# A change to a kernel

A Trainium2 kernel in Tile for eight cores. Each change is traced through the code before it is run; then its result is given, and at the end why.

## The inputs

From the reference program:

~~~python
D_MODEL = 1024
BATCH = 1
SEQ = 256
DEPTH = 1
POOL_WIDTH = D_MODEL // 2
POOL_WINDOWS = (2, 4, 8, 16)
N_POOL_GROUPS = 4
POOL_GROUP = POOL_WIDTH // N_POOL_GROUPS
HEAD_DIM = 64
N_Q_HEADS = (D_MODEL // 2) // HEAD_DIM
N_KV_HEADS = N_Q_HEADS // 4
Q_PER_KV = N_Q_HEADS // N_KV_HEADS
ATTN_WIDTH = N_Q_HEADS * HEAD_DIM
KV_WIDTH = N_KV_HEADS * HEAD_DIM
WINDOW = 128
BLOCK = 128
N_BUCKETS = 32
MAX_DISTANCE = 128
N_EXPERTS = 32
TOP_K = 4
D_FF = D_MODEL
SWIGLU_LIMIT = 7.0
SWIGLU_ALPHA = 1.702
RMS_EPS = 1e-5
IN_WIDTH = POOL_WIDTH + ATTN_WIDTH + 2 * KV_WIDTH + 2 * D_MODEL
SPLITS = (POOL_WIDTH,
          POOL_WIDTH + ATTN_WIDTH,
          POOL_WIDTH + ATTN_WIDTH + KV_WIDTH,
          POOL_WIDTH + ATTN_WIDTH + 2 * KV_WIDTH,
          POOL_WIDTH + ATTN_WIDTH + 2 * KV_WIDTH + D_MODEL)
kernel_name = "hybrid_pool_swa_sink_moe"
_drawn_inputs = setup_float32
def setup_float32(seed: int = 0) -> dict:
    key = jax.random.key(0)
    ks = jax.random.split(key, 20)
    f32 = jnp.float32
    n = lambda k, shape, s: jax.random.normal(k, shape, f32) * s
    return {
        "x": n(ks[0], (BATCH, SEQ, D_MODEL), 1.0),
        "norm1_g": 1.0 + n(ks[1], (DEPTH, D_MODEL), 0.02),
        "w_in": n(ks[2], (DEPTH, D_MODEL, IN_WIDTH), D_MODEL ** -0.5),
        "pool_w": n(ks[3], (DEPTH, N_POOL_GROUPS, POOL_GROUP, POOL_GROUP), POOL_GROUP ** -0.5),
        "pool_scale": 1.0 + n(ks[4], (DEPTH, POOL_WIDTH), 0.02),
        "w_pool_proj": n(ks[5], (DEPTH, POOL_WIDTH, D_MODEL), POOL_WIDTH ** -0.5),
        "sinks": n(ks[6], (DEPTH, N_Q_HEADS), 1.0),
        "w_attn_proj": n(ks[7], (DEPTH, ATTN_WIDTH, D_MODEL), ATTN_WIDTH ** -0.5),
        "w_out": n(ks[8], (DEPTH, D_MODEL, D_MODEL), D_MODEL ** -0.5),
        "norm2_g": 1.0 + n(ks[9], (DEPTH, D_MODEL), 0.02),
        "w_router": n(ks[10], (DEPTH, D_MODEL, N_EXPERTS), D_MODEL ** -0.5),
        "b_router": n(ks[11], (DEPTH, N_EXPERTS), 0.01),
        "w_up": n(ks[12], (DEPTH, N_EXPERTS, D_MODEL, 2 * D_FF), D_MODEL ** -0.5),
        "b_up": n(ks[13], (DEPTH, N_EXPERTS, 2 * D_FF), 0.01),
        "w_down": n(ks[14], (DEPTH, N_EXPERTS, D_FF, D_MODEL), D_FF ** -0.5),
        "b_down": n(ks[15], (DEPTH, N_EXPERTS, D_MODEL), 0.01),
        "rel_bias": n(ks[16], (N_BUCKETS, N_Q_HEADS), 0.5),
        "final_g": 1.0 + n(ks[17], (D_MODEL,), 0.02),
    }
def setup_float32(seed=0):
    import zlib
    import numpy as np
    out = dict(_drawn_inputs(seed))
    spreads = {}
    factors = {'sinks': 2.829, 'b_up': 8.0, 'b_down': 8.0, 'final_g': 2.871}
    for name, (base, spread) in spreads.items():
        noise = np.random.default_rng([zlib.crc32(name.encode()), seed]).standard_normal(out[name].shape)
        drawn = base * np.exp(spread * noise) if base else spread * noise
        out[name] = __import__('jax').numpy.asarray(drawn.astype(out[name].dtype))
    for name, factor in factors.items():
        out[name] = (out[name] * factor).astype(out[name].dtype)
    return out
def setup_inputs():
    return {k: jnp.asarray(v).astype(jnp.bfloat16) for k, v in setup_float32(0).items()}
~~~

## The kernel

This version passes the check below. Lines that stand in the diff are not repeated here, as marked.

~~~python
import math
import numpy as np
import ml_dtypes
from concourse import mybir, bass
G8 = [list(range(8))]
C = ("core_a", "core_b", "hbm")
AF = mybir.ActivationFunctionType
OP = mybir.AluOpType
BF = mybir.dt.bfloat16
F32 = mybir.dt.float32
AX = mybir.AxisListType
def input_shard_spec():
    return {
        "w_up": (None, C, None, None),
        "w_down": (None, C, None, None),
        "b_up": (None, C, None),
        "b_down": (None, C, None),
        "w_attn_proj": (None, None, C),
        "w_pool_proj": (None, None, C),
        "w_out": (None, C, None),
    }
def t5_bucket(dist):
    d = np.maximum(dist, 1).astype(np.float32)
    large = 16 + (np.log(d / 16) / math.log(128 / 16) * 16).astype(np.int32)
# ... lines 25 to 36 stand in the diff
            onehot[t5_bucket(np.array([255 - i]))[0], i] = 1.0
        else:
            onehot[32, i] = 1.0
    band = np.zeros((4, 256, 256), np.float32)
    for g, w in enumerate((2, 4, 8, 16)):
        for s in range(256):
            lo = max(0, s - w + 1)
# ... lines 44 to 54 stand in the diff
    x = ins["x"][0]
    w_in = ins["w_in"][0]
    out = outs[0][0]
# ... lines 58 to 67 stand in the diff
    warm = st([128, 1], F32, "warm")
    nc.gpsimd.memset(warm[:], 0.0)
    nc.scalar.activation(warm[:], warm[:], AF.Exp)
# ... lines 71 to 78 stand in the diff
    nc.sync.dma_start(out=wA[:, :, 0:64], in_=wv[:, :, bass.ds(pid * 64 + 512, 64)])
# ... lines 80 to 87 stand in the diff
    nc.sync.dma_start(out=rb[:], in_=ins["rel_bias"][:, bass.ds(pid, 1)])
    BB = st([128, 386], BF, "BB")
    sk1 = st([128, 1], BF, "sk1")
# ... lines 91 to 103 stand in the diff
    wd_d = ins["w_down"][0]
    wu, wd = [], []
    stream = []
    def piece(out_, in_):
        d = nc.sync.dma_start(out=out_, in_=in_)
        if len(stream) >= 4:
            tc.add_manual_dep(d.ins, stream[-4].ins.name, mybir.DependencyInfo(mybir.DependencyClass.Sync, mybir.DependencyReason.DATA), reason="throttle")
        stream.append(d)
    def extra(n):
# ... lines 113 to 119 stand in the diff
            nc.sync.dma_start(out=pw[:], in_=ins["pool_w"][0].rearrange("g (p k) d -> (g p) k d", k=4))
        if n == 4:
            nc.sync.dma_start(out=wpp[:], in_=ins["w_pool_proj"][0].rearrange("(g d) f -> d g f", d=128))
        if n == 5:
# ... lines 124 to 136 stand in the diff
            for k in range(4):
# ... lines 138 to 147 stand in the diff
            if e < 3:
                for q in range(2):
                    piece(t[:, 2 * k + q, :], wdv[:, 2 * k + q, :])
# ... lines 151 to 170 stand in the diff
    bp = bank([128, 384])
    nc.tensor.matmul(bp[:], rbw[:], oh[:], start=True, stop=True)
    vrow = st([128, 384], BF, "vrow")
    nc.vector.tensor_copy(vrow[:], bp[:])
    nc.scalar.dma_start(out=skew[:, :], in_=vrow[:])
    sk = skew[:, :].flatten()[127 : 127 + 128 * 383].rearrange("(p w) -> p w", w=383)
    nc.scalar.dma_start(out=BB[:, 129:385], in_=sk[:, 0:256])
    nc.gpsimd.tensor_copy(BB[:, 128:129], sk1[:])
    nc.gpsimd.tensor_copy(BB[:, 385:386], sk1[:])
    nc.gpsimd.tensor_copy(BB[:, 0:128], BB[:, 257:385])
    ssq = st([128, 2], F32, "ssq")
# ... lines 182 to 187 stand in the diff
        nc.gpsimd.tensor_tensor(rs1[:, b : b + 1], rs1[:, b : b + 1], mhalf[:], OP.pow)
        nc.vector.tensor_scalar(xn[:, b, :], xs[:, b, :], rs1[:, b : b + 1], None, OP.mult)
# ... lines 190 to 196 stand in the diff
        for j in range(8):
            nc.tensor.matmul(qp[:, i, :], wA[:, j, i * 64 : i * 64 + 64], hT[:, j, :], start=(j == 0), stop=(j == 7))
    nc.vector.tensor_scalar(qk[:, 0, :], qp[:, 0, :], 0.125, None, OP.mult)
    nc.scalar.copy(qk[:, 1, :], qp[:, 1, :])
    vu = st([128, 2, 128], BF, "vu")
    vp = bank([128, 2, 128])
    for b in range(2):
        for j in range(8):
            nc.tensor.matmul(vp[:, b, :], hT[:, j, b * 128 : (b + 1) * 128], wA[:, j, 128:256], start=(j == 0), stop=(j == 7))
    nc.scalar.copy(vu[:], vp[:])
    sp = bank([128, 386])
    nc.tensor.matmul(sp[:], ident, BB[:], start=True, stop=False, skip_group_check=True)
    nc.tensor.matmul(sp[:, 0:128], qk[:, 0, 0:128], qk[:, 1, 0:128], start=False, stop=True, skip_group_check=True)
    nc.tensor.matmul(sp[:, 129:385], qk[:, 0, 128:256], qk[:, 1, :], start=False, stop=True, skip_group_check=True)
    nmx = st([128, 2], F32, "nmx")
    nc.vector.tensor_reduce(nmx[:, 0:1], sp[:, 0:129], AX.X, OP.max, negate=True)
    nc.vector.tensor_reduce(nmx[:, 1:2], sp[:, 129:386], AX.X, OP.max, negate=True)
    pe = st([128, 386], BF, "pe")
    den = st([128, 2], F32, "den")
    nc.scalar.activation(pe[:, 0:129], sp[:, 0:129], AF.Exp, bias=nmx[:, 0:1], accum_out=den[:, 0:1])
    nc.scalar.activation(pe[:, 129:386], sp[:, 129:386], AF.Exp, bias=nmx[:, 1:2], accum_out=den[:, 1:2])
    rden = st([128, 2], F32, "rden")
    nc.vector.reciprocal(rden[:], den[:])
    pn = st([128, 3, 128], BF, "pn")
    nc.vector.tensor_scalar(pn[:, 0, :], pe[:, 0:128], rden[:, 0:1], None, OP.mult)
    nc.vector.tensor_scalar(pn[:, 1:3, :].rearrange("p a b -> p (a b)"), pe[:, 129:385], rden[:, 1:2], None, OP.mult)
    tp = bank([128, 3, 128], BF)
    for i in range(3):
        nc.tensor.transpose(tp[:, i, :], pn[:, i, :], ident)
    pT = st([128, 3, 128], BF, "pT")
    nc.vector.tensor_copy(pT[:], tp[:])
    az = bank([128, 256])
    for b in range(2):
        nc.tensor.matmul(az[64:128, :], vu[:, b, 64:128], band[:, b, :], start=(b == 0), stop=(b == 1), skip_group_check=True)
    nc.tensor.matmul(az[0:64, 0:128], vu[:, 0, 0:64], pT[:, 0, :], start=True, stop=True, skip_group_check=True)
    nc.tensor.matmul(az[0:64, 128:256], vu[:, 0, 0:64], pT[:, 1, :], start=True, stop=False, skip_group_check=True)
    nc.tensor.matmul(az[0:64, 128:256], vu[:, 1, 0:64], pT[:, 2, :], start=False, stop=True, skip_group_check=True)
    azs = st([128, 256], BF, "azs")
    nc.vector.tensor_copy(azs[:], az[:])
    G1 = st([128, 8, 256], BF, "G1")
    def exchange(stream, dst, src, **kw):
        with tc.collective(replica_groups=G8, shared_outs=[dst], sems=1, stream=stream) as cc:
            (r,) = cc.sems
            inc = cc.remote_dma_broadcast_einops(dst, src, remote_sem=r, **kw)
            cc.wait_inc(r, inc, acquire=[dst])
    exchange("s0", G1[:], azs[:], repeat="R p f -> S p R f")
    th = st([128, 2, 256], F32, "th")
    gp = bank([128, 2, 256])
    for i in range(2):
        for j in range(8):
            nc.tensor.matmul(gp[:, i, :], wG[:, j, i * 128 : i * 128 + 128], hT[:, j, :], start=(j == 0), stop=(j == 7))
    nc.scalar.activation(th[:], gp[:], AF.Tanh, scale=0.5)
    tp = bank([128, 4, 128], BF)
    for k in range(4):
# ... lines 251 to 257 stand in the diff
        for k in range(4):
            c = 4 * h + k
            nc.tensor.matmul(mp[64:128, k, :], pwT[:, c * 16 : c * 16 + 16, :].rearrange("d p k -> d (p k)"), wpp[:, c // 2, :], start=True, stop=True)
        nc.scalar.copy(M[64:128, 4 * h : 4 * h + 4, :], mp[64:128])
    ya = bank([128, 256])
    yp = bank([128, 256])
    for c in range(8):
        nc.tensor.matmul(ya[:], wap[:, c, :], G1[0:64, c, :], start=(c == 0), stop=(c == 7))
        nc.tensor.matmul(yp[:], M[64:128, c, :], G1[64:128, c, :], start=(c == 0), stop=(c == 7))
    m1 = st([128, 256], F32, "m1")
    m2 = st([128, 256], F32, "m2")
    mx = st([128, 256], BF, "mx")
# ... lines 270 to 291 stand in the diff
            nc.tensor.matmul(acc[:], ident, dst[:, r, :], start=False, stop=(r == 7))
        return acc
    def norm_scale(acc, name):
        sq = st([128, 256], BF, name + "_sq")
# ... lines 296 to 302 stand in the diff
        return r
    R1 = st([128, 8, 256], BF, "R1")
    acc = reduce_scatter(wpart, R1, xo[:], ident)
    x2 = st([128, 256], F32, "x2")
# ... lines 307 to 317 stand in the diff
    for k in range(2):
        nc.tensor.transpose(tpf[:, k, :], h2[:, k * 128 : (k + 1) * 128], identf[:])
    h2T = st([128, 2, 128], F32, "h2T")
# ... lines 321 to 327 stand in the diff
    nc.vector.max(top[:], lg[:])
    ntop = st([32, 1], F32, "ntop")
    nc.vector.tensor_scalar(ntop[:], top[:, 0:1], -1.0, None, OP.mult)
    ex = st([32, 32], F32, "ex")
    nc.scalar.activation(ex[:], lg[:], AF.Exp, bias=ntop[:])
    gs = st([32, 32], F32, "gs")
    gsum = st([32, 1], F32, "gsum")
    nc.vector.scalar_tensor_tensor(gs[:], lg[:], top[:, 3:4], ex[:], OP.is_ge, OP.mult, accum_out=gsum[:])
    grc = st([32, 1], F32, "grc")
    nc.vector.reciprocal(grc[:], gsum[:])
# ... lines 338 to 344 stand in the diff
    for a in range(2):
        nc.tensor.matmul(pp[:, a, :], (strict if a == 0 else incl), m[:, 0, :], start=True, stop=False)
# ... lines 347 to 352 stand in the diff
    for e in range(4):
        for a in range(2):
            nc.vector.tensor_scalar(P[:, e, a, :], iota1[:, 0:64], pos[:, a, e : e + 1], None, OP.is_equal)
# ... lines 356 to 460 stand in the diff
~~~

## The check

Each version is built for the chip and then run in the instruction-level simulator with its race detector on. The run must end, and the outputs must be finite and agree with the reference within bounds. A version can fail by a data race, a semaphore race, a deadlock, NaN or inf, wrong values, a read of memory that it has not written, or a refusal by the build. The simulator fills memory that was never written with NaN and refuses most reads of bytes that still belong to an earlier tile. Tile gives a tile its slot at its first write; tiles of one tag take their slots in the order in which the code first writes them, while other ready work may be reordered; a deadlock over slots is found when the kernel is built.

## Change 1, to the kernel above

~~~diff
--- before.py
+++ after.py
@@ -25,12 +25,6 @@
     large = np.minimum(large, 31)
     return np.where(dist < 16, dist, large).astype(np.int32)
 def constants():
-    eye = np.eye(128, dtype=np.float32)
-    iota1 = np.tile(np.concatenate([np.arange(1, 65), np.arange(1, 65)]).astype(np.float32), (128, 1))
-    strict = np.triu(np.ones((128, 128), np.float32), 1)
-    incl = np.triu(np.ones((128, 128), np.float32), 0)
-    quad = np.kron(np.eye(32, dtype=np.float32), np.ones((4, 4), np.float32))
-    main = np.concatenate([eye, iota1, strict, incl, quad], 1)
     onehot = np.zeros((33, 384), np.float32)
     for i in range(384):
         if 128 <= i <= 255:
@@ -44,11 +38,10 @@
             band[g, lo : s + 1, s] = 1.0 / min(s + 1, w)
             band[g, s, s] -= 1.0
     b = ml_dtypes.bfloat16
-    return main.astype(b), onehot.astype(b), band.astype(b)
+    return onehot.astype(b), band.astype(b)
 def kernel(tc, ins, outs):
     nc = tc.nc
-    main_np, onehot_np, band_np = constants()
-    c_main = nc.inline_tensor(main_np, name="c_main")
+    onehot_np, band_np = constants()
     c_onehot = nc.inline_tensor(onehot_np, name="c_onehot")
     c_band = nc.inline_tensor(band_np, name="c_band")
     skew = nc.dram_tensor("skew_rows", [128, 384], BF)
@@ -58,10 +51,13 @@
     sb = tc.alloc_tile_pool(name="sb", bufs=1)
     wpool = tc.alloc_tile_pool(name="wp", bufs=8)
     wk = tc.alloc_tile_pool(name="wk", bufs=2)
-    ps = tc.alloc_tile_pool(name="ps", bufs=8, space=bass.MemoryType.PSUM)
+    ps = tc.alloc_tile_pool(name="ps", bufs=4, space=bass.MemoryType.PSUM)
+    tags = ["bk", "acc"]
     def bank(shape, dt=F32):
-        return ps.tile(shape, dt, name="bk", tag="bk")
-    share = {"xs": "b0", "O": "b0", "xn": "b1", "part": "b1", "R1": "b1", "hT": "b7", "bu": "b7", "wap": "b8", "bd": "b8", "G1": "b2", "R2": "b2", "wpart": "b3", "full": "b3", "wA": "b4", "Y": "b4", "wG": "b5", "t2": "b5", "th": "b6", "S": "b6"}
+        t = tags[0]
+        tags.append(tags.pop(0))
+        return ps.tile(shape, dt, name="bk", tag=t)
+    share = {"xs": "b0", "partA": "b0", "fin": "b0", "wpart": "b0", "xn": "b1", "R1": "b1", "fullA": "b1", "hT": "b7", "bu": "b7", "wap": "b8", "bd": "b8", "G1": "b2", "R2A": "b2", "wA": "b4", "Y": "b4", "wG": "b5", "t2": "b5", "th": "b6", "S": "b6", "wo": "b9", "R2B": "b9", "fullB": "b10", "M": "b10", "m1": "c1", "x3A": "c1", "m2": "c2", "partB": "c2", "qk": "c3", "h2": "c3", "pwT": "c4", "P": "c4", "pw": "c5", "h2T": "c5", "wpp": "c6", "wrf": "c6", "vrow": "c7", "pn": "c7", "pT": "c8", "oh": "c8", "grow": "c9", "PG": "c9"}
     def st(shape, dt, name):
         return sb.tile(shape, dt, name=name, tag=share.get(name, name))
     pid = nc.sync.partition_id()
@@ -71,8 +67,15 @@
     xs = st([128, 2, 1024], BF, "xs")
     for b in range(2):
         nc.sync.dma_start(out=xs[:, b, :], in_=x[b * 128 : (b + 1) * 128, :])
-    cm = st([128, 640], BF, "cm")
-    nc.scalar.dma_start(out=cm[:], in_=c_main[:, :])
+    ones = st([128, 128], BF, "ones")
+    nc.gpsimd.memset(ones[:], 1.0)
+    def mask(name, pattern, op, base, mul):
+        t = st([128, 128], BF, name)
+        nc.gpsimd.affine_select(t[:], ones[:], pattern, op, 0.0, base=base, channel_multiplier=mul)
+        return t[:]
+    mhalf = st([128, 1], F32, "mhalf")
+    nc.gpsimd.memset(mhalf[:], -0.5)
+    ident = mask("ident", [[-1, 128]], OP.is_equal, 0, 1)
     wA = st([128, 8, 256], BF, "wA")
     wG = st([128, 8, 256], BF, "wG")
     wv = w_in.rearrange("(j p) f -> p j f", p=128)
@@ -80,8 +83,9 @@
     nc.sync.dma_start(out=wA[:, :, 64:128], in_=wv[:, :, bass.ds((pid // 4) * 64 + 1024, 64)])
     nc.sync.dma_start(out=wA[:, :, 128:192], in_=wv[:, :, bass.ds((pid // 4) * 64 + 1152, 64)])
     nc.sync.dma_start(out=wA[:, :, 192:256], in_=wv[:, :, bass.ds(pid * 64, 64)])
-    g1 = st([128, 8], BF, "g1")
-    nc.scalar.dma_start(out=g1[:], in_=ins["norm1_g"][0].rearrange("(j p) -> p j", p=128))
+    rows = st([12, 128], BF, "rows")
+    nc.scalar.dma_start(out=rows[0:8, :], in_=ins["norm1_g"][0].rearrange("(j p) -> j p", p=128))
+    nc.scalar.dma_start(out=rows[8:12, :], in_=ins["pool_scale"][0].rearrange("(g d) -> g d", d=128))
     oh = st([33, 384], BF, "oh")
     nc.scalar.dma_start(out=oh[:], in_=c_onehot[:, :])
     rb = st([32, 1], BF, "rb")
@@ -91,13 +95,12 @@
     nc.sync.dma_start(out=sk1[:], in_=ins["sinks"][0, bass.ds(pid, 1)].partition_broadcast(128))
     band = st([128, 2, 256], BF, "band")
     pw = st([128, 4, 128], BF, "pw")
-    psc = st([128, 4], BF, "psc")
     wpp = st([128, 4, 128], BF, "wpp")
     wap = st([64, 8, 128], BF, "wap")
     wo = st([128, 1024], BF, "wo")
     xo = st([128, 256], BF, "xo")
-    g2 = st([128, 256], BF, "g2")
-    gf = st([128, 256], BF, "gf")
+    xo_view = x.rearrange("(a s q) f -> s a q f", a=2, s=8)
+    grow = st([4, 3, 256], BF, "grow")
     wr = st([128, 8, 32], BF, "wr")
     br = st([32, 32], BF, "br")
     wu_d = ins["w_up"][0]
@@ -113,7 +116,6 @@
         if n == 1:
             nc.sync.dma_start(out=wG[:, :, 0:128], in_=wv[:, :, bass.ds(pid * 128 + 1280, 128)])
             nc.sync.dma_start(out=band[:], in_=c_band[bass.ds(pid // 2, 1)].rearrange("o (b p) s -> p (o b) s", p=128))
-            nc.sync.dma_start(out=psc[:], in_=ins["pool_scale"][0].rearrange("(g d) -> d g", d=128))
         if n == 2:
             nc.sync.dma_start(out=wG[:, :, 128:256], in_=wv[:, :, bass.ds(pid * 128 + 2304, 128)])
         if n == 3:
@@ -124,13 +126,14 @@
             nc.sync.dma_start(out=wap[:], in_=ins["w_attn_proj"][0].rearrange("(c r) f -> r c f", r=64))
         if n == 6:
             nc.sync.dma_start(out=wo[:], in_=ins["w_out"][0])
-            nc.sync.dma_start(out=xo[:], in_=x.rearrange("t (c f) -> (t c) f", c=4)[bass.ds(pid * 128, 128), :])
+            for c in range(4):
+                nc.sync.dma_start(out=xo[c * 32 : c * 32 + 32, :], in_=xo_view[bass.ds(pid, 1), :, :, c * 256 : c * 256 + 256].rearrange("s a q f -> (s a) q f"))
             nc.sync.dma_start(out=wr[:], in_=ins["w_router"][0].rearrange("(j p) e -> p j e", p=128))
-            nc.sync.dma_start(out=g2[:], in_=ins["norm2_g"][0].rearrange("(o c f) -> o c f", o=1, c=4).broadcast_to([32, 4, 256]))
+            nc.sync.dma_start(out=grow[:, 0, :], in_=ins["norm2_g"][0].rearrange("(c f) -> c f", c=4))
+            nc.sync.dma_start(out=grow[:, 1, :], in_=ins["final_g"].rearrange("(c f) -> c f", c=4))
+            nc.sync.dma_start(out=grow[:, 2, 0:64], in_=ins["final_g"][768:1024].rearrange("(c f) -> c f", c=4))
             nc.sync.dma_start(out=br[:], in_=ins["b_router"][0].partition_broadcast(32))
-        if n == 7:
-            nc.sync.dma_start(out=gf[:], in_=ins["final_g"].rearrange("(o c f) -> o c f", o=1, c=4).broadcast_to([32, 4, 256]))
-    for e in range(4):
+    def load_up(e, after=lambda n: None):
         halves = []
         for h in range(2):
             t = wpool.tile([128, 4, 2048], BF, name="w", tag="w")
@@ -138,10 +141,10 @@
                 for q in range(2):
                     qs = slice(q * 1024, (q + 1) * 1024)
                     piece(t[:, k, qs], wu_d[e].rearrange("(j p) f -> p j f", p=128)[:, 4 * h + k, qs])
-                if e == 0:
-                    extra(4 * h + k + 1)
+                after(4 * h + k + 1)
             halves.append(t)
         wu.append(halves)
+    def load_down(e):
         t = wpool.tile([128, 8, 1024], BF, name="w", tag="w")
         wdv = wd_d[e].rearrange("(j p) f -> p j f", p=128)
         for k in range(4):
@@ -151,20 +154,33 @@
             else:
                 piece(t[:, :, k * 256 : (k + 1) * 256], wdv[:, :, k * 256 : (k + 1) * 256])
         wd.append(t)
-    ident = cm[:, 0:128]
-    iota1 = cm[:, 128:256]
-    strict = cm[:, 256:384]
-    incl = cm[:, 384:512]
-    quad = st([128, 128], F32, "quad")
-    nc.gpsimd.tensor_copy(quad[:], cm[:, 512:640])
+    load_up(0, extra)
+    load_up(1)
+    load_down(0)
+    load_up(2)
+    load_down(1)
+    load_up(3)
+    load_down(2)
+    load_down(3)
+    strict = mask("strict", [[1, 128]], OP.is_gt, 0, -1)
+    incl = mask("incl", [[1, 128]], OP.is_ge, 0, -1)
+    iota1t = st([128, 2, 64], BF, "iota1")
+    nc.gpsimd.iota(iota1t[:], [[0, 2], [1, 64]], base=1, channel_multiplier=0, allow_small_or_imprecise_dtypes=True)
+    iota1 = iota1t[:].rearrange("p a b -> p (a b)")
     identf = st([128, 128], F32, "identf")
-    nc.gpsimd.tensor_copy(identf[:], cm[:, 0:128])
-    mhalf = st([128, 1], F32, "mhalf")
-    nc.gpsimd.memset(mhalf[:], -0.5)
+    nc.gpsimd.tensor_copy(identf[:], ident)
+    quad = st([128, 4, 32], F32, "quad")
+    nc.gpsimd.tensor_add(quad[:, 0, :], identf[:, 0:32], identf[:, 32:64])
+    nc.gpsimd.tensor_add(quad[:, 1, :], identf[:, 64:96], identf[:, 96:128])
+    nc.gpsimd.tensor_add(quad[:, 0, :], quad[:, 0, :], quad[:, 1, :])
+    for c in range(1, 4):
+        nc.gpsimd.tensor_copy(quad[:, c, :], quad[:, 0, :])
     sel = st([4, 4, 128], BF, "sel")
-    nc.gpsimd.tensor_copy(sel[:], cm[0:4, 0:4].unsqueeze(2).to_broadcast([4, 4, 128]))
+    nc.gpsimd.tensor_copy(sel[:], ident[0:4, 0:4].unsqueeze(2).to_broadcast([4, 4, 128]))
     sel2 = st([4, 4, 128], BF, "sel2")
     nc.gpsimd.tensor_scalar(sel2[:], sel[:], 2.0, None, OP.mult)
+    blk = st([4, 4, 32], BF, "blk")
+    nc.gpsimd.tensor_copy(blk[:], sel[:, :, 0:32])
     rbw = st([33, 128], BF, "rbw")
     nc.gpsimd.memset(rbw[32:33, :], -1e30)
     nc.vector.tensor_copy(rbw[0:32, :], rb[:].to_broadcast([32, 128]))
@@ -182,6 +198,11 @@
     xn = st([128, 2, 1024], BF, "xn")
     rs1 = st([128, 2], F32, "rs1")
     hT = st([128, 8, 256], BF, "hT")
+    cols = st([128, 12], BF, "cols")
+    tp = bank([128, 12], BF)
+    nc.tensor.transpose(tp[:], rows[:], ident[0:12, 0:12])
+    nc.vector.tensor_copy(cols[:], tp[:])
+    g1, psc = cols[:, 0:8], cols[:, 8:12]
     for b in range(2):
         nc.scalar.activation(xn[:, b, :], xs[:, b, :], AF.Square, accum_out=ssq[:, b : b + 1])
         nc.vector.tensor_scalar(rs1[:, b : b + 1], ssq[:, b : b + 1], 1.0 / 1024, 1e-5, OP.mult, OP.add)
@@ -190,7 +211,7 @@
         tp = bank([128, 8, 128], BF)
         for j in range(8):
             nc.tensor.transpose(tp[:, j, :], xn[:, b, j * 128 : (j + 1) * 128], ident)
-        nc.vector.tensor_tensor(hT[:, :, b * 128 : (b + 1) * 128], tp[:], g1[:].unsqueeze(2).to_broadcast([128, 8, 128]), OP.mult)
+        nc.vector.tensor_tensor(hT[:, :, b * 128 : (b + 1) * 128], tp[:], g1.unsqueeze(2).to_broadcast([128, 8, 128]), OP.mult)
     qk = st([64, 2, 256], BF, "qk")
     qp = bank([64, 2, 256])
     for i in range(2):
@@ -251,7 +272,7 @@
         nc.tensor.transpose(tp[:, k, :], pw[:, k, :], ident)
     pwT = st([128, 128, 4], BF, "pwT")
     for k in range(4):
-        nc.vector.tensor_tensor(pwT[:, :, k].rearrange("d (g p) -> d g p", g=4), tp[:, k, :].rearrange("d (g p) -> d g p", g=4), psc[:].unsqueeze(2).to_broadcast([128, 4, 32]), OP.mult)
+        nc.vector.tensor_tensor(pwT[:, :, k].rearrange("d (g p) -> d g p", g=4), tp[:, k, :].rearrange("d (g p) -> d g p", g=4), psc.unsqueeze(2).to_broadcast([128, 4, 32]), OP.mult)
     M = st([128, 8, 128], BF, "M")
     for h in range(2):
         mp = bank([128, 4, 128])
@@ -270,22 +291,30 @@
     nc.vector.scalar_tensor_tensor(m1[:], th[:, 0, :], 1.0, yp[:], OP.add, OP.mult)
     nc.vector.scalar_tensor_tensor(m2[:], th[:, 1, :], 1.0, ya[:], OP.add, OP.mult)
     nc.vector.tensor_add(mx[:], m1[:], m2[:])
+    gains = st([128, 2, 256], F32, "gains")
+    gainB = st([128, 64], F32, "gainB")
+    gb_ = bank([128, 2, 256])
+    nc.tensor.matmul(gb_[:].rearrange("p a b -> p (a b)"), blk[:].rearrange("p a b -> p (a b)"), grow[:, 0:2, :].rearrange("p a b -> p (a b)"), start=True, stop=True)
+    nc.scalar.copy(gains[:], gb_[:])
+    gb_ = bank([128, 64])
+    nc.tensor.matmul(gb_[:], blk[:].rearrange("p a b -> p (a b)"), grow[:, 2, 0:64], start=True, stop=True)
+    nc.scalar.copy(gainB[:], gb_[:])
     bu = st([4, 2048], BF, "bu")
     bd = st([4, 1024], BF, "bd")
     nc.gpsimd.dma_start(out=bu[:], in_=ins["b_up"][0])
     nc.gpsimd.dma_start(out=bd[:], in_=ins["b_down"][0])
-    wpart = st([128, 2, 1024], BF, "wpart")
+    wpart = st([128, 4, 2, 256], BF, "wpart")
     for a in range(2):
         for n in range(2):
             pb = bank([128, 512])
-            nc.tensor.matmul(pb[:], mx[:, a::2], wo[:, n * 512 : (n + 1) * 512], start=True, stop=True)
+            nc.tensor.matmul(pb[:], mx[:, a * 128 : a * 128 + 128], wo[:, n * 512 : (n + 1) * 512], start=True, stop=True)
             if n == 0:
-                nc.vector.tensor_scalar(wpart[:, a, 0:512], pb[:], 0.5, None, OP.mult)
+                nc.vector.tensor_scalar(wpart[:, 0:2, a, :], pb[:].rearrange("p (c f) -> p c f", c=2), 0.5, None, OP.mult)
             else:
-                nc.scalar.mul(wpart[:, a, 512:1024], pb[:], 0.5)
-    RSP = "R (S q) a (c f) -> S (q a c) R f"
+                nc.scalar.mul(wpart[:, 2:4, a, :], pb[:].rearrange("p (c f) -> p c f", c=2), 0.5)
+    RSP = "R (S q) c a f -> S (c a q) R f"
     def reduce_scatter(src, dst, extra, extra_ident):
-        exchange("s1", dst[:], src[:], rearrange=RSP, sizes=dict(q=16, c=4))
+        exchange("s1", dst[:], src[:], rearrange=RSP, sizes=dict(q=16))
         acc = bank([128, 256])
         nc.tensor.matmul(acc[:], extra_ident, extra, start=True, stop=False)
         for r in range(8):
@@ -296,7 +325,7 @@
         s = st([128, 1], F32, name + "_s")
         nc.scalar.activation(sq[:], acc, AF.Square, accum_out=s[:])
         tot = bank([128, 1])
-        nc.tensor.matmul(tot[:], quad[:], s[:], start=True, stop=True)
+        nc.tensor.matmul(tot[:], quad[:].rearrange("p c f -> p (c f)"), s[:], start=True, stop=True)
         r = st([128, 1], F32, name + "_r")
         nc.vector.tensor_scalar(r[:], tot[:], 1.0 / 1024, 1e-5, OP.mult, OP.add)
         nc.gpsimd.tensor_tensor(r[:], r[:], mhalf[:], OP.pow)
@@ -307,11 +336,16 @@
     nc.vector.tensor_copy(x2[:], acc[:])
     r2 = norm_scale(acc[:], "n2")
     h2 = st([128, 256], F32, "h2")
-    nc.vector.scalar_tensor_tensor(h2[:], x2[:], r2[:], g2[:], OP.mult, OP.mult)
+    nc.vector.scalar_tensor_tensor(h2[:], x2[:], r2[:], gains[:, 0, :], OP.mult, OP.mult)
     h2b = st([128, 256], BF, "h2b")
     nc.vector.tensor_copy(h2b[:], h2[:])
-    t2 = st([128, 2, 1024], BF, "t2")
-    exchange("s2", t2[:], h2b[:], repeat="R (q a c) f -> S (R q) a (c f)", sizes=dict(a=2, c=4))
+    t2 = st([128, 4, 2, 256], BF, "t2")
+    exchange("s2", t2[:], h2b[:], repeat="R (c a q) f -> S (R q) c a f", sizes=dict(a=2, c=4))
+    x2B = st([128, 64], F32, "x2B")
+    xb = bank([128, 64])
+    for c in range(4):
+        nc.tensor.matmul(xb[c * 32 : c * 32 + 32, :], identf[96:128, 96:128], x2[96:128, c * 64 : c * 64 + 64], start=True, stop=True, skip_group_check=True, tile_position=(96, c * 32))
+    nc.vector.tensor_copy(x2B[:], xb[:])
     wrf = st([128, 8, 32], F32, "wrf")
     nc.gpsimd.tensor_copy(wrf[:], wr[:])
     tpf = bank([128, 2, 128])
@@ -321,7 +355,7 @@
     nc.vector.tensor_copy(h2T[:], tpf[:])
     lp = bank([32, 32])
     for j in range(8):
-        nc.tensor.matmul(lp[:], h2T[:, j % 2, (j // 2)::4], wrf[:, j, :], start=(j == 0), stop=(j == 7))
+        nc.tensor.matmul(lp[:], h2T[:, j % 2, (j // 2) * 32 : (j // 2) * 32 + 32], wrf[:, j, :], start=(j == 0), stop=(j == 7))
     lg = st([32, 32], F32, "lg")
     nc.vector.tensor_add(lg[:], lp[:], br[:])
     top = st([32, 8], F32, "top")
@@ -338,7 +372,7 @@
     gsb = st([32, 32], F32, "gsb")
     nc.vector.tensor_scalar(gsb[:], gs[:], grc[:], 0.5, OP.mult, OP.mult)
     gt = st([128, 2, 4], F32, "gt")
-    exchange("s3", gt[:], gsb[:], rearrange="R (q a) (S e) -> S (R q) a e", sizes=dict(a=2, e=4))
+    exchange("s3", gt[:], gsb[:], rearrange="R (a q) (S e) -> S (R q) a e", sizes=dict(a=2, e=4))
     m = st([128, 2, 4], BF, "m")
     nc.vector.tensor_scalar(m[:], gt[:], 0.0, None, OP.is_gt)
     pp = bank([128, 2, 4])
@@ -347,6 +381,11 @@
         nc.tensor.matmul(pp[:, a, :], strict, m[:, 1, :], start=False, stop=True)
     pos = st([128, 2, 4], F32, "pos")
     nc.vector.scalar_tensor_tensor(pos[:], pp[:], 1.0, m[:], OP.add, OP.mult)
+    cb = bank([1, 4])
+    for a in range(2):
+        nc.tensor.matmul(cb[:], ones[:, 0:1], m[:, a, :], start=(a == 0), stop=(a == 1))
+    most = st([1, 1], mybir.dt.int32, "most")
+    nc.vector.tensor_reduce(most[:], cb[:], AX.X, OP.max)
     P = st([128, 4, 2, 64], BF, "P")
     PG = st([128, 4, 2, 128], BF, "PG")
     S = st([128, 4, 2, 128], BF, "S")
@@ -356,105 +395,156 @@
     for e in range(4):
         for a in range(2):
             nc.vector.tensor_scalar(PG[:, e, a, :], iota1, pos[:, a, e : e + 1], gt[:, a, e : e + 1], OP.is_equal, OP.mult)
-    xgs = {}
-    def gather(e):
+    tags[:] = ["bk"]
+    acc4 = [[ps.tile([128, 2, 2, 128], F32, name="acc", tag="acc") for _ in range(2)] for _ in range(2)]
+    ALL = slice(0, 4)
+    def gather(onehot):
         xg = wk.tile([128, 8, 64], BF, name="xg")
         gb = bank([128, 8, 64])
         for j in range(8):
             for a in range(2):
-                nc.tensor.matmul(gb[:, j, :], t2[:, a, j * 128 : (j + 1) * 128], P[:, e, a, :], start=(a == 0), stop=(a == 1))
+                nc.tensor.matmul(gb[:, j, :], t2[:, j // 2, a, j % 2 * 128 : j % 2 * 128 + 128], onehot[:, a, :], start=(a == 0), stop=(a == 1))
         nc.scalar.copy(xg[:], gb[:])
-        xgs[e] = xg
-    def up(e):
-        xg = xgs[e]
-        actT = wk.tile([128, 8, 64], BF, name="actT")
-        act = wk.tile([128, 2, 256], BF, name="act")
+        return xg
+    def up(e, xg, w, tag="act"):
+        act = wk.tile([128, 2, 256], BF, name="act", tag=tag)
         g = wk.tile([128, 2, 256], BF, name="g")
         t = wk.tile([128, 2, 256], BF, name="t")
         l = wk.tile([128, 2, 256], BF, name="l")
-        tps = bank([128, 4, 128], BF)
-        for k in range(2):
-            b_ = bank([128, 512])
+        bks = [bank([128, 512]) for _ in range(2)]
+        def mm(j, k):
             for h in range(2):
                 cs = slice((2 * k + h) * 512, (2 * k + h + 1) * 512)
-                nc.tensor.matmul(b_[64 * h : 64 * h + 64, :], sel[:, e, 0:64], bu[:, cs], start=True, stop=False, skip_group_check=True)
-            for j in range(8):
-                for h in range(2):
-                    cs = slice((2 * k + h) * 512, (2 * k + h + 1) * 512)
-                    nc.tensor.matmul(b_[64 * h : 64 * h + 64, :], xg[:, j, :], wu[e][j // 4][:, j % 4, cs], start=False, stop=(j == 7), skip_group_check=True)
+                o = bks[k][64 * h : 64 * h + 64, :]
+                if j < 0:
+                    nc.tensor.matmul(o, sel[:, e, 0:64], bu[:, cs], start=True, stop=False, skip_group_check=True)
+                else:
+                    nc.tensor.matmul(o, xg[:, j, :], w[j // 4][:, j % 4, cs], start=False, stop=(j == 7), skip_group_check=True)
+        for j in range(-1, 8):
+            for k in range(2):
+                mm(j, k)
+        for k in range(2):
+            b_ = bks[k]
             nc.vector.tensor_scalar(g[:, k, :], b_[:, 0::2], 7.0, None, OP.min)
             nc.scalar.activation(t[:, k, :], g[:, k, :], AF.Tanh, scale=0.851)
             nc.vector.tensor_scalar(l[:, k, :], b_[:, 1::2], 7.0, -7.0, OP.min, OP.max)
             nc.vector.scalar_tensor_tensor(l[:, k, :], l[:, k, :], 1.0, g[:, k, :], OP.add, OP.mult)
             nc.vector.scalar_tensor_tensor(act[:, k, :], t[:, k, :], 1.0, l[:, k, :], OP.add, OP.mult)
-        return act, tps, actT
-    def flip(act, tps, actT):
+        return act
+    def flip(act, tag="actT"):
+        actT = wk.tile([128, 8, 64], BF, name="actT", tag=tag)
+        tps = bank([128, 4, 128], BF)
         for k in range(2):
             for i in range(2):
                 nc.tensor.transpose(tps[:, 2 * k + i, :], act[:, k, i * 128 : (i + 1) * 128], ident)
-            nc.scalar.copy(actT[:, 4 * k : 4 * k + 4, :].rearrange("p (h i) s -> p i h s", h=2), tps[:, 2 * k : 2 * k + 2, :].rearrange("p i (h s) -> p i h s", h=2))
+        nc.scalar.copy(actT[:].rearrange("p (k h i) s -> p k i h s", k=2, h=2), tps[:].rearrange("p (k i) (h s) -> p k i h s", k=2, h=2))
         return actT
-    def down(e, act, qs):
+    def down(e, act, w, dst, qs):
         b_ = bank([128, 4, 128])
-        for h in range(2):
-            o = b_[64 * h : 64 * h + 64, qs, :]
-            cv = lambda ap: ap.rearrange("p (q h i) -> p q h i", q=4, h=2)[:, qs, h, :]
-            nc.tensor.matmul(o, sel2[:, e, 0:64], cv(bd[:, :]), start=True, stop=False, skip_group_check=True)
+        def mm(lhsT, r, **kw):
+            for h in range(2):
+                nc.tensor.matmul(b_[64 * h : 64 * h + 64, qs, :], lhsT, r.rearrange("p (q h i) -> p q h i", q=4, h=2)[:, qs, h, :], skip_group_check=True, **kw)
+        mm(sel2[:, e, 0:64], bd[:, :], start=True, stop=False)
         for j in range(8):
-            for h in range(2):
-                o = b_[64 * h : 64 * h + 64, qs, :]
-                cv = lambda ap: ap.rearrange("p (q h i) -> p q h i", q=4, h=2)[:, qs, h, :]
-                nc.tensor.matmul(o, act[:, j, :], cv(wd[e][:, j, :]), start=False, stop=(j == 7), skip_group_check=True)
-        nc.scalar.copy(Y[:, e, qs, :], b_[:, qs, :])
+            mm(act[:, j, :], w[:, j, :], start=False, stop=(j == 7))
+        nc.scalar.copy(dst[:, qs, :], b_[:, qs, :])
+    def scatter(s_, y, qs, start=False):
+        for a in range(2):
+            for qp in range(2):
+                lo, hi = max(qs.start, 2 * qp), min(qs.stop, 2 * qp + 2)
+                if lo < hi:
+                    for h in range(2):
+                        nc.tensor.matmul(acc4[a][qp][:, lo - 2 * qp : hi - 2 * qp, h, :], s_[64 * h : 64 * h + 64, a, :], y[64 * h : 64 * h + 64, lo:hi, :], start=start, stop=True, skip_group_check=True)
     Y = st([128, 4, 4, 128], BF, "Y")
-    O = st([128, 2, 1024], BF, "O")
-    part = st([128, 2, 1024], BF, "part")
-    def hview(t, a, h, qs):
-        return t[:, a, :].rearrange("p (q h i) -> p q h i", q=4, h=2)[:, qs, h, :]
-    def scatter(es, dst, qs, base=None):
+    def spread(dst, src):
+        tb = bank([128, 2, 128], BF)
         for a in range(2):
-            bks = [bank([128, 4, 128]) for _ in range(2)]
-            if base is not None:
-                for h in range(2):
-                    nc.tensor.matmul(bks[h][:, qs, :], ident, hview(base, a, h, qs), start=True, stop=False)
-            for i, e in enumerate(es):
-                for h in range(2):
-                    nc.tensor.matmul(bks[h][:, qs, :], S[64 * h : 64 * h + 64, e, a, :], Y[64 * h : 64 * h + 64, e, qs, :], start=(base is None and i == 0), stop=(i == len(es) - 1))
-            nc.vector.tensor_copy(hview(dst, a, 0, qs), bks[0][:, qs, :])
-            nc.scalar.copy(hview(dst, a, 1, qs), bks[1][:, qs, :])
-    ALL = slice(0, 4)
-    gather(0)
-    tb = bank([128, 4, 2, 128], BF)
-    for e in range(4):
-        act = up(e)
-        if e < 3:
-            gather(e + 1)
-        act = flip(*act)
+            nc.tensor.transpose(tb[:, a, :], src[:, a, :], ident)
+        nc.scalar.copy(dst, tb[:])
+    acts = [up(0, gather(P[:, 0]), wu[0])]
+    for e in range(3):
+        acts.append(up(e + 1, gather(P[:, e + 1]), wu[e + 1]))
         if e == 0:
             for ee in range(4):
+                spread(S[:, ee], PG[:, ee])
+        if e < 2:
+            down(e, flip(acts[e]), wd[e], Y[:, e], ALL)
+            scatter(S[:, e], Y[:, e], ALL, start=(e == 0))
+    ow = [wpool.tile([128, 4, 2048], BF, name="w", tag="w") for _ in range(2)]
+    od = wpool.tile([128, 8, 1024], BF, name="w", tag="w")
+    count = nc.values_load(most[0:1, 0:1], min_val=0, max_val=256)
+    with tc.If(count > 64):
+        for e in range(4):
+            for h in range(2):
+                nc.sync.dma_start(out=ow[h][:], in_=wu_d[e].rearrange("(j p) f -> p j f", p=128)[:, 4 * h : 4 * h + 4, :])
+            nc.sync.dma_start(out=od[:], in_=wd_d[e].rearrange("(j p) f -> p j f", p=128))
+            for r in range(1, 4):
+                pr = wk.tile([128, 2], F32, name="pr")
+                nc.vector.tensor_scalar(pr[:], pos[:, :, e], -64.0 * r, None, OP.add)
+                P2 = wk.tile([128, 2, 64], BF, name="P2")
+                PG2 = wk.tile([128, 2, 128], BF, name="PG2")
                 for a in range(2):
-                    nc.tensor.transpose(tb[:, ee, a, :], PG[:, ee, a, :], ident)
-            nc.scalar.copy(S[:], tb[:])
-        if e < 3:
-            down(e, act, ALL)
-        else:
-            scatter([0, 1, 2], O, ALL)
-            down(e, act, slice(0, 3))
-            scatter([3], part, slice(0, 3), base=O)
-            down(e, act, slice(3, 4))
-            scatter([3], part, slice(3, 4), base=O)
-    R2 = st([128, 8, 256], BF, "R2")
-    exchange("s4", R2[:], part[:], rearrange=RSP, sizes=dict(q=16, c=4))
-    acc = bank([128, 256])
-    for r in range(8):
-        nc.tensor.matmul(acc[:], ident, R2[:, r, :], start=(r == 0), stop=(r == 7))
-    x3 = st([128, 256], F32, "x3")
-    nc.vector.tensor_add(x3[:], acc[:], x2[:])
-    rf = norm_scale(x3[:], "nf")
-    of = st([128, 256], BF, "of")
-    nc.vector.scalar_tensor_tensor(of[:], x3[:], rf[:], gf[:], OP.mult, OP.mult)
-    full = st([128, 2, 1024], BF, "full")
-    exchange("s5", full[:], of[:], repeat="R (q a c) f -> S (R q) a (c f)", sizes=dict(a=2, c=4))
-    nc.sync.dma_start(out=out.rearrange("(p a) d -> p a d", a=2), in_=full[:])
+                    nc.vector.tensor_scalar(P2[:, a, :], iota1[:, 0:64], pr[:, a : a + 1], None, OP.is_equal)
+                    nc.vector.tensor_scalar(PG2[:, a, :], iota1, pr[:, a : a + 1], gt[:, a, e : e + 1], OP.is_equal, OP.mult)
+                S2 = wk.tile([128, 2, 128], BF, name="S2")
+                spread(S2[:], PG2)
+                a_ = flip(up(e, gather(P2), ow, "act2"), "actT2")
+                Y2 = wk.tile([128, 4, 128], BF, name="Y2")
+                down(e, a_, od, Y2, ALL)
+                scatter(S2, Y2, ALL)
+    a2 = flip(acts[2])
+    a3 = flip(acts[3])
+    down(2, a2, wd[2], Y[:, 2], ALL)
+    scatter(S[:, 2], Y[:, 2], ALL)
+    partA = st([128, 3, 2, 256], BF, "partA")
+    partB = st([128, 4, 2, 64], BF, "partB")
+    for q in range(4):
+        down(3, a3, wd[3], Y[:, 3], slice(q, q + 1))
+        scatter(S[:, 3], Y[:, 3], slice(q, q + 1))
+        for a in range(2):
+            dst = partB[:, :, a, :] if q == 3 else partA[:, q, a, :].rearrange("p (c f) -> p c f", c=4)
+            (nc.scalar.copy if a else nc.vector.tensor_copy)(dst, acc4[a][q // 2][:, q % 2].rearrange("p h (g f) -> p (h g) f", g=2))
+    R2A = st([96, 8, 256], BF, "R2A")
+    R2B = st([128, 8, 64], BF, "R2B")
+    ofA = st([96, 256], BF, "ofA")
+    ofB = st([128, 66], BF, "ofB")
+    fullA = st([128, 3, 2, 256], BF, "fullA")
+    fullB = st([128, 4, 2, 66], BF, "fullB")
+    sA = st([128, 1], F32, "sA")
+    sB = st([128, 1], F32, "sB")
+    x3A = st([96, 256], F32, "x3A")
+    x3B = st([128, 64], F32, "x3B")
+    sqA = st([96, 256], BF, "sqA")
+    sqB = st([128, 64], BF, "sqB")
+    nc.gpsimd.memset(sA[:], 0.0)
+    exchange("s4", R2A[:], partA[:], rearrange=RSP, sizes=dict(q=16))
+    exchange("s6", R2B[:], partB[:], rearrange=RSP, sizes=dict(q=16))
+    tags[:] = ["bk"]
+    def total(n, src):
+        b_ = bank([n, src.shape[2]])
+        for r in range(8):
+            nc.tensor.matmul(b_[:], ident[0:n, 0:n], src[:, r, :], start=(r == 0), stop=(r == 7))
+        return b_
+    aA = total(96, R2A)
+    nc.vector.tensor_add(x3A[:], aA[:], x2[0:96, :])
+    nc.scalar.activation(sqA[:], x3A[:], AF.Square, accum_out=sA[0:96, :])
+    nc.vector.tensor_mul(ofA[:], x3A[:], gains[0:96, 1, :])
+    exchange("s5", fullA[:], ofA[:], repeat="R (c a q) f -> S (R q) c a f", sizes=dict(a=2, c=3))
+    aB = total(128, R2B)
+    nc.vector.tensor_add(x3B[:], aB[:], x2B[:])
+    nc.vector.tensor_mul(ofB[:, 0:64], x3B[:], gainB[:])
+    nc.scalar.activation(sqB[:], x3B[:], AF.Square, accum_out=sB[:])
+    nc.vector.tensor_add(ofB[:, 64:66].bitcast(F32), sA[:], sB[:])
+    exchange("s7", fullB[:], ofB[:], repeat="R (c a q) f -> S (R q) c a f", sizes=dict(a=2, c=4))
+    rf = st([128, 2], F32, "rf")
+    nc.vector.tensor_reduce(rf[:], fullB[:, :, :, 64:66].bitcast(F32).rearrange("p c a o -> p a (c o)"), AX.X, OP.add)
+    nc.vector.tensor_scalar(rf[:], rf[:], 1.0 / 1024, 1e-5, OP.mult, OP.add)
+    nc.gpsimd.tensor_tensor(rf[:], rf[:], mhalf[:].to_broadcast([128, 2]), OP.pow)
+    fin = st([128, 2, 1024], BF, "fin")
+    ov = out.rearrange("(a p) d -> p a d", a=2)
+    for a in range(2):
+        nc.vector.tensor_scalar(fin[:, a, 0:768].rearrange("p (c f) -> p c f", c=3), fullA[:, :, a, :], rf[:, a : a + 1], None, OP.mult)
+        nc.scalar.mul(fin[:, a, 768:1024].rearrange("p (c f) -> p c f", c=4), fullB[:, :, a, 0:64], rf[:, a : a + 1])
+        nc.sync.dma_start(out=ov[:, a, :], in_=fin[:, a, :])
     for p_ in (ps, wk, wpool, sb):
         p_.release()
~~~

### Trace

1. Hunks in order.
 - `constants` drops `c_main`. Masks now come from `memset`, `affine_select` and `iota` on GpSimd.
 - The PSUM pool becomes two tags, `bk` and `acc`, of 4 banks each, and `bank` alternates them. The `share` map is rewritten.
 - `rows` and a transpose into `cols` replace `g1` and `psc`. `grow` and `blk` feed `gains` and `gainB`.
 - Weights are ordered up0, up1, down0, up2, down1, up3, down2, down3. Token layout becomes (c a q), with `xo`, `wpart` and `t2` reshaped.
 - `x2B`, `cb` and `most` are new, with a `tc.If(count > 64)` overflow path.
 - Scatter accumulates in four `acc` banks, `acc4[a][qp]`, instead of going through `O` and `part`.
 - The final reduction splits into A (96 partitions) and B (64 columns), with exchanges s4 to s7.

2. Masks. `ident` is `affine_select` with pattern -f, multiplier +1, `is_equal`, so p - f = 0, the identity. `strict` keeps f - p > 0, which matches `triu(…, 1)`; `incl` keeps f - p >= 0. `iota1` runs 1 to 64 twice. `quad` sums four 32-column pieces of the identity, giving 1 where p mod 32 equals f mod 32. Under (c a q) a token's four chunks sit 32 partitions apart, so this is the required sum. All of these operands are in SBUF, so GpSimd may hold them.

3. Does `cols` read unwritten bytes? `rows[0:8]` and `rows[8:12]` fill all 12 partitions, and `ident[0:12, 0:12]` is 12 by 12. The output is [128, 12] bf16, the input dtype. Columns 0:8 are norm1 and 8:12 are pool scale. `grow[:, 2, 64:256]` is never written, but the second gain matmul reads only `grow[:, 2, 0:64]` and the first only rows 0:2. Closed.

4. Could the weight ring deadlock? The first eight tiles are up0 (2), up1 (2), down0, up2 (2), down1. The next two, up3, need `up(0)` finished; down2 and down3 then need `up(1)`. `up(2)` already has its weights, and `up(3)` needs only the pair freed by `up(0)`. `ow` and `od` are first written inside the If, after all four `up` calls and two `down` calls in code order. No cycle appears.

5. Activations under `act`, two slots: acts 0 and 1 are live together. `flip(acts[0])` stands before `up(2)`, and `flip(acts[1])` before `up(3)`. At the end acts 2 and 3 hold the slots. The overflow path uses `act2` and `actT2`, so it never asks for theirs. This ring is served.

6. PSUM slots. Each `acc4` tile is 2·2·128·4 = 2048 bytes, one bank, and four of them take the whole `acc` tag. `tags[:] = ["bk"]` precedes them, so later `bank` calls use the other four. `up` holds two, with room for `gather`, `flip` or `spread`. The copies leaving each of these need no later `bk` tile, so there is no slot cycle.

7. Which instructions write one `acc4` bank? The inner lines are `for h in range(2):` and a matmul into `acc4[a][qp][:, lo - 2 * qp : hi - 2 * qp, h, :]` with `s_[64 * h : 64 * h + 64, a, :]` and `y[64 * h : 64 * h + 64, lo:hi, :]`. First trip, e = 0, a = 0, qp = 0, lo = 0, hi = 2:
 - h = 0 contracts over SBUF partitions 0 to 63 and writes columns 0:128 and 256:384 of the bank, partitions 0 to 127.
 - h = 1 contracts over partitions 64 to 127 and writes columns 128:256 and 384:512 of the same bank and the same partitions.

 The row tile comes from the operands' start partition, so these are row tiles 0 and 64 of the array. They are adjacent on TensorE with nothing between them.

8. Does queue order make the pair safe? The Trainium skill's page "PSUM — Partial Sum Buffer" says that different row tiles may not access one bank at once, and that software must order them; disjoint columns do not help. Tile gives two TensorE instructions only queue order, which does not cover different row tiles. The removed scatter held `bks = [bank([128, 4, 128]) for _ in range(2)]` and wrote `bks[h]`, one bank per row tile. The new tile puts both h in one bank. Each matmul has 256 fp32 columns, well above the four for which the page records the collision error. This is a PSUM bank conflict at the first scatter.

9. The start flags on the same lines. For e = 0 both h pass `start=True`. The h = 1 start clears the written bits of the whole 2 KiB bank on all four quadrants, including the columns h = 0 just wrote. At e = 1, h = 0 has `start=False`, finds its bits clear and overwrites. Expert 0's contribution is lost from half the columns in all four `acc4` banks. The PSUM page states that this raises no error, so it shows only when outputs are compared: a second, certain fault, met later.

10. Middle and last trips. e = 1, 2 and 3 repeat the h pair into the same banks without start. For e = 3, each q writes one 128-column block per h in bank q // 2, and row tiles 0 and 64 share it again. The engine copies of `acc4` at q = 0 and q = 2 against the next matmul are same-bank pairs of different engines, which Tile serializes.

11. Is there another row-tile pair? `ya` uses partitions 0:64 and `yp` uses 64:128, in separate banks. `xb` has `tile_position=(96, c * 32)`: one row tile, four column tiles. `up` and `down` contract over all 128 rows after a short bias matmul on rows 0 to 3. Only `scatter` alternates halves within a bank.

12. The tail. `sA` is cleared over 128 partitions before 96 receive the sum. `ofB[:, 64:66]` starts at byte 128 and holds one fp32. `fullB` rows of 132 bytes keep it 4-byte aligned. The partial sums per token (three c in A, four in B) reach `rf`, since B carries sA + sB. No alignment fault found there.

13. Weighing. Two faults sit in `scatter`. The bank conflict is present at the first h pair, during the run; the lost expert-0 sum shows only in the final comparison. The forecast is a PSUM bank conflict first, with wrong values behind it should the conflict not be reported.

Verdict before the run: it fails with a data race (chance of passing: 12 in 100).

### Result

The version failed with a data race.

~~~text
concourse.bass_interp.WorkerRaceCondition: Worker process crashed during simulation: 1 (exit code 1), 2 (exit code 1), 3 (exit code 1), 4 (exit code 1), 5 (exit code 1), 6 (exit code 1), 7 (exit code 1), 8 (exit code 1)
Worker 1 raised bass_rust.PsumBankConflict: PSUM bank conflict (core 0): PE WRITE(acc_613) and the earlier PE WRITE(acc_613) both use PSUM bank 5, partitions 0-31, and nothing orders them: the earlier instruction is PE instruction #583 and engine PE is only synchronized with PE instructions through #569. PSUM collision: two Tensor Engine matmuls from different row tiles (stationary operands at SBUF partitions 0 and 64, tiling mode 64x128) write the same PSUM bank quadrant (partitions 0-127 and 0-127) without ordering. The PE array runs different row tiles of one tiling mode concurrently; on tr [cut]
Prior Instruction I-803 :  PE Matmult wait:S[Activation_88]>=29 out=[dt.float32@acc_613_set:[[512, 128], [256, 2], [1, 128]]] in=[dt.bfloat16@Y_617_set:[[2048, 64], [1, 256]], dt.bfloat16@S_596_set:[[1024, 64], [1, 128]]] start_tensor_calc=True stop_tensor_calc=True tile_size=(64, 128) tile_position=(0, 0) ldweights=False  layer=timed_kernel
Current Instruction I-804 :  PE Matmult out=[dt.float32@acc_613_set+128:[[512, 128], [256, 2], [1, 128]]] in=[dt.bfloat16@Y_617_set+131072:[[2048, 64], [1, 256]], dt.bfloat16@S_596_set+65536:[[1024, 64], [1, 128]]] start_tensor_calc=True stop_tensor_calc=True tile_size=(64, 128) tile_position=(64, 0) ldweights=False  layer=timed_kernel
Prior Instruction Traceback:
File "kernel.py", line 472, in kernel
scatter(S[:, e], Y[:, e], ALL, start=(e == 0))
File "kernel.py", line 457, in scatter
nc.tensor.matmul(acc4[a][qp][:, lo - 2 * qp : hi - 2 * qp, h, :], s_[64 * h : 64 * h + 64, a, :], y[64 * h : 64 * h + 64, lo:hi, :], start=start, stop=True, skip_group_check=True)
~~~

## Why change 1 failed

Another version passed the same check. Against the failing version (the hunks that bear on the fault; one other is left out):

~~~diff
--- before.py
+++ after.py
@@ -396,7 +396,7 @@
         for a in range(2):
             nc.vector.tensor_scalar(PG[:, e, a, :], iota1, pos[:, a, e : e + 1], gt[:, a, e : e + 1], OP.is_equal, OP.mult)
     tags[:] = ["bk"]
-    acc4 = [[ps.tile([128, 2, 2, 128], F32, name="acc", tag="acc") for _ in range(2)] for _ in range(2)]
+    acc4 = [[ps.tile([128, 4, 128], F32, name="acc", tag="acc") for _ in range(2)] for _ in range(2)]
     ALL = slice(0, 4)
     def gather(onehot):
         xg = wk.tile([128, 8, 64], BF, name="xg")
@@ -450,11 +450,8 @@
         nc.scalar.copy(dst[:, qs, :], b_[:, qs, :])
     def scatter(s_, y, qs, start=False):
         for a in range(2):
-            for qp in range(2):
-                lo, hi = max(qs.start, 2 * qp), min(qs.stop, 2 * qp + 2)
-                if lo < hi:
-                    for h in range(2):
-                        nc.tensor.matmul(acc4[a][qp][:, lo - 2 * qp : hi - 2 * qp, h, :], s_[64 * h : 64 * h + 64, a, :], y[64 * h : 64 * h + 64, lo:hi, :], start=start, stop=True, skip_group_check=True)
+            for h in range(2):
+                nc.tensor.matmul(acc4[a][h][:, qs, :], s_[64 * h : 64 * h + 64, a, :], y[64 * h : 64 * h + 64, qs, :], start=start, stop=True, skip_group_check=True)
     Y = st([128, 4, 4, 128], BF, "Y")
     def spread(dst, src):
         tb = bank([128, 2, 128], BF)
@@ -502,8 +499,12 @@
         down(3, a3, wd[3], Y[:, 3], slice(q, q + 1))
         scatter(S[:, 3], Y[:, 3], slice(q, q + 1))
         for a in range(2):
-            dst = partB[:, :, a, :] if q == 3 else partA[:, q, a, :].rearrange("p (c f) -> p c f", c=4)
-            (nc.scalar.copy if a else nc.vector.tensor_copy)(dst, acc4[a][q // 2][:, q % 2].rearrange("p h (g f) -> p (h g) f", g=2))
+            for h in range(2):
+                if q == 3:
+                    dst, src = partB[:, 2 * h : 2 * h + 2, a, :], acc4[a][h][:, q, :].rearrange("p (c f) -> p c f", c=2)
+                else:
+                    dst, src = partA[:, q, a, h * 128 : h * 128 + 128], acc4[a][h][:, q, :]
+                (nc.scalar.copy if h else nc.vector.tensor_copy)(dst, src)
     R2A = st([96, 8, 256], BF, "R2A")
     R2B = st([128, 8, 64], BF, "R2B")
     ofA = st([96, 256], BF, "ofA")
~~~

The message names I-803 and I-804 and traces I-803 to `scatter(S[:, e], Y[:, e], ALL, start=(e == 0))`; I-804 reads the same `S` and `Y` tiles from partition 64, which is the next trip of h. In `scatter` the loop `for h in range(2):` writes `acc4[a][qp][:, lo - 2 * qp : hi - 2 * qp, h, :]` from `s_[64 * h : 64 * h + 64, a, :]`. So h = 0 runs on the row tile at partition 0 and h = 1 on the one at partition 64, and both write one [128, 2, 2, 128] fp32 tile, 2048 bytes, one bank, on all 128 partitions. The columns are disjoint, which does not help. The second matmul carries no wait; the engine is synchronized with itself only through #569, and the prior write is #583.

The deciding rule stands in the message and in the Trainium skill's PSUM page: different row tiles of one tiling mode may not write one bank quadrant unordered. Tile adds queue order only.

The removed code kept `bks[h]`, one bank per row tile. The repair returns to that: `acc4[a][h][:, qs, :]` with a [128, 4, 128] tile per h, and the evacuation re-indexed to match. This is a cure, because no bank sees two row tiles any more. A chip would be harmed: the page reports error 1004 at four or more fp32 columns per matmul, and these have 256 (not run on a chip here).

The trace in hindsight. The forecast was right. Step 8 decided it, with step 7's partitions and columns; the message repeats both. Step 10 errs with "For e = 3, each q writes one 128-column block per h in bank q // 2": there are two such banks per q, one for each a. Step 9's second fault follows the PSUM page: the h = 1 start clears the bits of h = 0's columns, so expert 1 overwrites them. No run shows it, since the race stopped this one. The passing version does not have it: each h owns its bank and has one start over all four q. Step 12 closed the `bitcast(F32)` tail without a run reaching it. The printed hunks of the other version do not touch those lines and one hunk is left out, so whether they passed as written stays open. No step rested on left-out lines.

To carry over. When a change repacks matmul outputs into shared PSUM banks, list for each bank the start partitions of the operands that feed it: two different row tiles of one tiling mode that write the same bank quadrant need separate banks, or a wait or an explicit drain between them, and a second start on the same quadrants of one bank clears the first group's bits.
